# A change to a kernel

A Trainium2 kernel in Tile. Each change is traced through the code before it is run; then its result is given, and at the end why.

## The inputs

From the reference program:

~~~python
D_MODEL = 2048
BATCH = 1
SEQ = 256
DEPTH = 1
N_MIXERS = 2
N_META = 16
CONV_WIDTH = 31
HEAD_DIM = 64
N_HEADS = D_MODEL // HEAD_DIM
N_KV_HEADS = N_HEADS // 8
GROUP = N_HEADS // N_KV_HEADS
WINDOW = 128
BLOCK = 128
N_BUCKETS = 32
MAX_DISTANCE = 128
D_FF = ((8 * D_MODEL + 3 * 256 - 1) // (3 * 256)) * 256
QKV_WIDTH = (N_HEADS + 2 * N_KV_HEADS) * HEAD_DIM
RMS_EPS = 1e-6
LN_EPS = 1e-5
NEG_INF = -1e30
CHUNK = 64
FOX_HEADS = 8
FOX_HEAD_DIM = 128
FOX_WIDTH = FOX_HEADS * FOX_HEAD_DIM
Q_BLOCK = 128
FORGET_BIAS_INIT = 3.0
POOL_WINDOWS = (2, 4, 8, 16)
POOL_GROUPS = len(POOL_WINDOWS)
POOL_WIDTH = 1024
POOL_GROUP_DIM = POOL_WIDTH // POOL_GROUPS
N_BRANCHES = 2
IN_SPLITS = (
    FOX_WIDTH,
    2 * FOX_WIDTH,
    3 * FOX_WIDTH,
    3 * FOX_WIDTH + FOX_HEADS,
    3 * FOX_WIDTH + FOX_HEADS + POOL_WIDTH,
)
IN_COLS = 3 * FOX_WIDTH + FOX_HEADS + POOL_WIDTH + N_BRANCHES * D_MODEL
PEER_HEADS = 8
PEER_KEYS = 128
PEER_EXPERTS = PEER_KEYS * PEER_KEYS
def setup_inputs(seed=0):
    out = dict(first_inputs(seed))
    for name, value in second_inputs(seed + 1).items():
        if name != "x":
            out[name + "_2"] = value
    return out
def setup_inputs(seed=0):
    import zlib
    import numpy as np
    out = dict(_drawn_inputs(seed))
    spreads = {}
    factors = {'norm_ffn_post': 3.568,
     'norm1_g_2': 5.072,
     'q_norm_g_2': 8.0,
     'k_norm_g_2': 22.011,
     'pool_scale_2': 17.574,
     'norm2_g_2': 30.344}
    for name, (base, spread) in spreads.items():
        noise = np.random.default_rng([zlib.crc32(name.encode()), seed]).standard_normal(out[name].shape)
        drawn = base * np.exp(spread * noise) if base else spread * noise
        out[name] = jnp.asarray(drawn.astype(out[name].dtype))
    for name, factor in factors.items():
        out[name] = (out[name] * factor).astype(out[name].dtype)
    return out
~~~

## The kernel

This version passes the check below. Parts that the changes do not touch are left out, as marked.

~~~python
import numpy as np
from contextlib import ExitStack
import concourse.bass as bass
from concourse import mybir
F32 = mybir.dt.float32
F32R = mybir.dt.float32r
U32 = mybir.dt.uint32
AF = mybir.ActivationFunctionType
ALU = mybir.AluOpType
P = 128
D = 2048
KD = 16
T = 256
TM = 272
FSPL = 4
FM = 11
NB = 3
UB, UW = 8, 1024
# ... lines 19 to 24 stand in the diff
NPE = {15: 16}
NA, NB2 = 3, 2
MDMA = 11
KM = 4
# ... lines 29 to 43 stand in the diff
class Weights:
    def __init__(self, K, srcs):
        self.K, self.srcs = K, srcs
        self.loaded = self.done = 0
        self.gate = ()
        self.raw, self.hl = {}, {}
    def load_to(self, n, step=UW):
        while self.loaded <= min(n, len(self.srcs) - 1):
# ... lines 52 to 58 stand in the diff
        self.load_to(i)
        self.hl[i] = self.K.whl.tile([P, 2, UW], F32R, tag="hl", name=f"wh{i}")
        self.K.nc.scalar.activation(self.hl[i][:, 0], self.raw[i], AF.Copy)
    def split_to(self, n, prio=PRIO):
        nc = self.K.nc
        while self.done <= min(n, len(self.srcs) - 1):
            i = self.done
            self.load_to(i)
            if self.srcs[i][1]:
                r = self.raw[i]
                with self.K.tc.high_priority(offset=prio), ExitStack() as ctx:
                    for g in self.gate:
                        ctx.enter_context(self.K.tc.issue_after(g.ins))
# ... lines 72 to 78 stand in the diff
    def H(self, i, o, n=P):
        return self.hl[i][:, 0, o:o + n]
    def L(self, i, o, n=P):
        return self.hl[i][:, 1, o:o + n]
class Kern:
    def __init__(self, ctx, tc, A, out):
        self.tc, self.nc, self.A, self.out = tc, tc.nc, A, out
        pool = lambda name, bufs, **k: ctx.enter_context(tc.tile_pool(name=name, bufs=bufs, **k))
        self.pool = pool
        self.cst = pool("cst", 1)
        self.wraw = pool("wraw", NRAW)
        self.whl = pool("whl", NHL)
        self.tmp = pool("tmp", 3)
        self.small = pool("small", 2)
        self.psA = pool("psA", 5, space=bass.MemoryType.PSUM)
        self.psB = pool("psB", 3, space=bass.MemoryType.PSUM)
# ... lines 95 to 104 stand in the diff
        self.hooks = []
        self.held = None
# ... lines 107 to 119 stand in the diff
        self.hooks.append([n, f])
    def run_hooks(self, n=1):
        for x in self.hooks:
            x[0] -= n
        due = [x for x in self.hooks if x[0] <= 0]
        self.hooks = [x for x in self.hooks if x[0] > 0]
        for x in due:
            with self.tc.issue_after(self.mm.ins):
                x[1]()
    def flush_hooks(self):
# ... lines 130 to 138 stand in the diff
    def f_block(self, ps, t, o, x, first, last, turn=False, n=T):
        w = [(2 * n, self.W.H(t, o)), (n, self.W.L(t, o))]
        for i, (c, b) in enumerate(w[::-1] if turn else w):
            self.mm = self.nc.tensor.matmul(ps[:, :c], b, x[:, :c], start=first and i == 0, stop=last and i == 1)
        self.run_hooks()
    def s_block(self, ps, t, o, x, first, last, one, n=T):
        nc = self.nc
        nc.tensor.matmul(ps[:, :n], self.W.H(t, o), x[:, :n], start=first, stop=False)
        nc.tensor.matmul(ps[:, :n], self.W.L(t, o), x[:, :n], start=False, stop=False)
        self.mm = self.end = nc.tensor.matmul(ps[:, :n] if one else ps[:, n:2 * n], self.W.H(t, o), x[:, n:2 * n],
                                              start=False, stop=last)
        self.run_hooks()
    def join(self, out, ps, n=T, m=P):
        nc = self.nc
        t = self.tmp.tile([P, T], F32, tag="join", name=self.nm("join"))
        nc.scalar.activation(t[:m], ps[:m, n:2 * n], AF.Copy)
        nc.vector.tensor_tensor(out=out, in0=ps[:m, :n], in1=t[:m], op=ALU.add)
    def split(self, hl, x):
        nc = self.nc
        n = x.shape[-1]
        nc.scalar.activation(hl[:, :n], x, AF.Copy)
        nc.vector.tensor_tensor(out=hl[:, n:2 * n], in0=x, in1=hl[:, :n].bitcast(F32), op=ALU.subtract)
    def root(self, r, v, a, x, scale=1.0, bias=0.0):
# ... lines 162 to 174 left out
    def warm(self, ins, n):
        nc = self.nc
        with self.tc.issue_after(ins.ins) if ins else ExitStack():
            ps = self.psB.tile([P, 512], F32, tag="b", name=self.nm("warm"))
            for _ in range(n):
                mm = nc.tensor.matmul(ps[:, :P], self.ones, self.ones, start=True, stop=True)
        return mm
    def rms(self, r, ps, v=None):
        t = lambda: self.tmp.tile([P, 2 * TM], F32, tag="sq", name=self.nm("v"), bufs=2)[:, :r.shape[-1]]
        self.root(r, t() if v is None else v, t(), ps, 1.0 / D, 1e-6)
    def start_rms(self):
        nc = self.nc
        t = lambda: self.tmp.tile([P, 2 * TM], F32, tag="sq", name=self.nm("v"), bufs=2)[:, :T]
        r, a, ss = t(), t(), self.ss[:, :T]
        nc.scalar.activation(r, ss, AF.Abs_reciprocal_sqrt, scale=1.0 / D)
# ... lines 190 to 195 left out
    def sumsq(self, m, x, bias=0.0):
# ... lines 197 to 202 left out
        if m == KD - 1:
            with self.tc.issue_after(self.end.ins):
                self.ss = self.psB.tile([P, 512], F32, tag="b", name=self.nm("ss"))
# ... lines 206 to 218 left out
    def consts(self):
        nc, A = self.nc, self.A
# ... lines 221 to 223 left out
        self.ident = c.tile([P, P], F32, name="ident")
        self.iota = c.tile([P, P], F32, name="iota")
# ... lines 226 to 234 left out
    def stream(self):
        A = self.A
        s = []
        self.first = {}
        def put(a, hl=True):
            u = len(s)
            for c in range(0, 2048, UW):
                s.append((a[:, c:c + UW], hl))
            return u
        def add(name, aps, hl=lambda i: True, head=False):
# ... lines 245 to 267 left out
            self.gl_tile[m] = put(A["gl"][m])
# ... lines 269 to 271 left out
                    self.gl_tile[j] = put(A["gl"][j])
# ... lines 273 to 277 left out
        self.W = Weights(self, s)
    def w_in_split(self, i):
        return i in W_IN_SPLIT
    def conv_stage(self):
        nc, A, W = self.nc, self.A, self.W
        with ExitStack() as ctx:
# ... lines 284 to 286 left out
            hg = self.xp.tile([P, KD, TM], F32, tag="X", name="hg")
# ... lines 288 to 339 left out
            t0 = self.first["w_in"]
# ... lines 341 to 421 left out
            def moments(i):
# ... lines 423 to 425 left out
                for w, x in enumerate((conv[:, i], s2)):
                    if i <= MDMA:
                        nc.gpsimd.dma_start(out=wk["m"][w], in_=x, accum_op=ALU.add)
                    else:
                        mm = nc.tensor.matmul(mom[w], self.ones, x, start=False, stop=i == 15)
                return q, mm
            for i in range(16):
# ... lines 433 to 435 left out
                pg = product(2 * i + 1)
# ... lines 437 to 442 left out
                    t = self.xp.tile([P, 8192], F32, tag="X", name="work")
# ... lines 444 to 458 left out
            with self.tc.issue_after(x.ins), self.tc.issue_after(y.ins):
                mm = diagonal_taps(15)
# ... lines 461 to 476 left out
            def scale(k, w):
# ... lines 478 to 480 left out
            def silu_of(j):
                nc.scalar.activation(conv[:, j], conv[:, j], AF.Silu, bias=self.col("ln_b")[:, j:j + 1],
                                     scale=self.col("ln_g")[:, j:j + 1])
# ... lines 484 to 525 left out
    def gemm_f(self, name, nm, x, evac, kd=KD, first=False, last=False, mid=None):
        W = self.W
        t0 = self.first[name]
        m = 0
        xk = (lambda k: x[k // 12][:, k % 12]) if isinstance(x, list) else (lambda k: x[:, k])
        def ev(m, ps):
            if self.held is None:
                evac(m, ps)
            else:
                self.held.append(lambda: evac(m, ps))
# ... lines 536 to 577 left out
    def post(self, y, h, gpre, nhl):
        nc = self.nc
        rb = self.r2
        def scale(k, w):
# ... lines 582 to 591 left out
        with self.tc.high_priority(offset=3 * PRIO), self.tc.manual_schedule(engines=ORDERED):
            it = self.start_rms()
# ... lines 594 to 616 left out
        return self.xp.tile([P, KD, 2 * cols], F32R, tag="X", name=name)
    def run(self):
        nc, tc = self.nc, self.tc
        self.consts()
        self.stream()
        self.sq = self.cst.tile([P, T], F32, name="sq")
        self.r2 = self.cst.tile([P, T], F32, name="r2")
        silu = self.conv_stage()
        with ExitStack() as late:
            big = self.big = late.enter_context(tc.tile_pool(name="big", bufs=1, reuse_waits="tile"))
            self.ex = late.enter_context(tc.tile_pool(name="ex", bufs=1, reuse_waits="tile"))
            self.t2 = late.enter_context(tc.tile_pool(name="t2", bufs=2, reuse_waits="tile"))
            h = self.bp.tile([P, KD, T], F32, tag="B", name="h")
            nc.scalar.dma_start(h, self.A["hT"][:, :, TM - T:])
            y = big.tile([P, KD, T], F32, tag="C", name="y")
            self.ffn_stage(h, y, silu)
            mg, hd = self.mix_stage(self.n, h)
            h = big.tile([P, KD, T], F32, tag="C", name="h3")
            nc.scalar.dma_start(h, hd)
            xn, acc = self.out_stage(mg, h)
            self.drain()
# ... lines 638 to 646 stand in the diff
            self.expert_out(xn, acc)
    def row_scale(self, h, dst, wait, hold, v=None):
        nc, tc = self.nc, self.tc
        w = self.big.tile([P, 4, 2, T], F32, tag="A2", name=self.nm("sqs"))
        s = w[:, 0]
        nc.scalar.activation(s, h[:, :2], AF.Square)
        for k in range(2, KD, 2):
            t = w[:, 1 + k // 2 % 3]
            nc.scalar.activation(t, h[:, k:k + 2], AF.Square)
            with tc.issue_after(self.after[1].ins):
# ... lines 657 to 660 left out
        def sums():
            ps = self.psB.tile([P, 512], F32, tag="b", name=self.nm("ss"))
# ... lines 663 to 667 left out
        self.hook(wait, sums)
    def ffn_stage(self, h, y, silu):
        nc, big, r2 = self.nc, self.big, self.r2
        def ev_out(gpost, bias):
            def f(m, ps):
                if m == KD - 1:
                    b, g = self.col(bias)[:, m:m + 1], self.col(gpost)[:, m:m + 1]
                    self.sumsq(m, ps[:, :T], b)
                    nc.vector.tensor_scalar(y[:, m], ps[:, :T], b, g, op0=ALU.add, op1=ALU.mult)
                    return
                t = self.tmp.tile([P, T], F32, tag="join", name=self.nm("join"))
                nc.scalar.activation(t, ps[:, T:], AF.Identity, bias=self.col(bias)[:, m:m + 1])
                nc.vector.tensor_tensor(out=y[:, m], in0=ps[:, :T], in1=t, op=ALU.add)
                self.sumsq(m, y[:, m])
                nc.scalar.activation(y[:, m], y[:, m], AF.Copy, scale=self.col(gpost)[:, m:m + 1])
# ... lines 683 to 686 left out
        mid = big.tile([P, FM, 2 * T], F32R, tag="A", name="mid")
        st = {}
        def ev_gu(q):
            def f(m, ps):
                g = self.tmp.tile([P, T], F32, tag="gu", name=self.nm("gu"), bufs=4)
                self.join(g, ps)
                nc.vector.tensor_tensor(out=g, in0=g, in1=r2, op=ALU.mult)
                if m % 2 == 0:
                    nc.scalar.activation(g, g, AF.Silu)
                    st["g"] = g
                else:
                    nc.vector.tensor_tensor(out=g, in0=g, in1=st["g"], op=ALU.mult)
                    self.split(mid[:, m // 2], g)
            return f
        def ev_dn(q):
            def f(m, ps):
                if q == FSPL - 1 and m == KD - 1:
                    nc.vector.tensor_tensor(out=y[:, m], in0=ps[:, :T], in1=y[:, m], op=ALU.add)
                    self.sumsq(m, y[:, m])
                    nc.scalar.activation(y[:, m], y[:, m], AF.Copy, scale=self.col("ffn_post")[:, m:m + 1])
                    return
                t = self.tmp.tile([P, T], F32, tag="join", name=self.nm("join"))
                nc.scalar.activation(t, ps[:, T:], AF.Copy)
                if q == 0:
                    nc.vector.tensor_tensor(out=y[:, m], in0=ps[:, :T], in1=t, op=ALU.add)
                else:
                    nc.vector.tensor_tensor(out=t, in0=ps[:, :T], in1=t, op=ALU.add)
                    nc.vector.tensor_tensor(out=y[:, m], in0=y[:, m], in1=t, op=ALU.add)
                if q == FSPL - 1:
# ... lines 716 to 726 stand in the diff
            [P, T], F32, tag=tag, name=self.nm(tag), bufs=bufs)
        misc = self.col("misc")
        qkv = big.tile([P, 3, 8, T], F32, tag="A", name="qkv")
        ex = self.ex
        rc = ex.tile([P, 4, 16], F32, name="rc")
        nc.scalar.dma_start(rc, self.A["rc"])
        mask = ex.tile([P, 3 * P], F32, name="mask")
        nc.scalar.dma_start(mask, self.A["mask"])
        pbs = []
        for i in range(3):
            b = ex.tile([P, 16 + T], F32, name=f"pb{i}")
            nc.vector.memset(b[:, :16], 0.0)
            pbs.append(b)
# ... lines 740 to 756 left out
        raw = tmp("gu", 4)[:, :128].rearrange("p (k c) -> p k c", k=16)
# ... lines 758 to 765 left out
            def f(m, ps):
                dst = qkv[:, w, m]
                s = tmp("sqk", bufs=3)
                self.join(dst, ps)
                nc.scalar.activation(s, dst, AF.Square)
                nc.scalar.activation(dst, dst, AF.Copy, scale=gq[:, :1] if w == 0 else misc[:, 9:10])
                def sums():
                    if m == 0:
                        stat[w] = self.acc()
                    nc.tensor.matmul(stat[w][:8, :T], self.pick[:, 7 - m:15 - m], s, start=m == 0, stop=m == 7)
                    if m == 7:
                        finish[w]()
                self.hook(HS, sums)
            return f
        S = lambda nm: self.tmp.tile([P, T], F32, tag="gu", name=self.nm(nm), bufs=4)[:8]
# ... lines 781 to 786 left out
        def norm_q():
            r = inv_norm(0)
            def turn():
                ps = self.psB.tile([P, 512], F32, tag="b", name=self.nm("qt"))
                for c in range(2):
                    nc.tensor.transpose(ps[:, 8 * c:8 * c + 8], r[:, c * P:c * P + P], self.ident[:8, :8])
                lf["rq"] = ex.tile([P, 16], F32, name="rq")
                nc.scalar.activation(lf["rq"], ps[:, :16], AF.Copy)
# ... lines 795 to 803 left out
        def fetch(hd):
            cbs[hd] = self.t2.tile([P, 2, T], F32, tag="cb", name=self.nm("cb"), bufs=2)
# ... lines 806 to 815 left out
        def values():
            t0 = self.first["v"]
            for cc in range(2):
# ... lines 819 to 831 left out
                def ev(cc=cc, pss=pss):
                    for c in range(2):
                        nc.scalar.activation(v_tok[:, c, cc * 512:cc * 512 + 512], pss[c], AF.Copy,
                                             scale=r3c[:, c:c + 1])
# ... lines 836 to 838 left out
        def forget():
# ... lines 840 to 843 left out
            def ev():
# ... lines 845 to 864 left out
                cs = ex.tile([8, T], F32, name="csum2")
# ... lines 866 to 882 left out
        oh = {}
        def scores(hd, cb):
# ... lines 885 to 888 left out
            def soft():
# ... lines 890 to 896 left out
                st = self.small.tile([P, 4], F32, tag="sst", name=self.nm("sst"), bufs=3)
# ... lines 898 to 926 left out
        oh["o"] = big.tile([P, 8, 2 * T], F32R, tag="C", name="oT")
# ... lines 928 to 939 left out
        hd = self.dram.tile([P, KD, T], F32, name="hd")
# ... lines 941 to 945 left out
        gl = {}
        def ev_gl(m, ps):
            if m >= NGE:
                gl[m] = self.t2.tile([P, 3 * P], F32, tag="probT" if m % 2 else "prob", name=self.nm("gl"))[:, :T]
# ... lines 950 to 952 left out
        def mm_gl(m):
            t0 = self.gl_tile[m]
# ... lines 955 to 982 left out
        mg = [big.tile([P, 12, 2 * T], F32R, tag="A", name="mgA")]
        for m in range(16):
# ... lines 985 to 987 left out
            t0 = self.br_tile[m]
# ... lines 989 to 995 left out
            def ev_br(m=m, pss=pss):
# ... lines 997 to 1005 left out
                if m == 12:
                    mg.append(big.tile([P, 4, 2 * T], F32R, tag="A2", name="mgB"))
# ... lines 1008 to 1011 left out
    def out_stage(self, mg, h):
        nc = self.nc
        acc = self.bp.tile([P, 2, D], F32, tag="B", name="yacc")
        def ev(m, ps):
            if m < KD - 1:
                t = self.tmp.tile([P, T], F32, tag="join", name=self.nm("join"))
                self.join(t, ps)
            else:
                t = ps[:, :T]
            nc.vector.tensor_tensor(out=h[:, m], in0=h[:, m], in1=t, op=ALU.add)
            self.sumsq(m, h[:, m])
# ... lines 1023 to 1035 left out
        def scale(k, w):
# ... lines 1037 to 1039 left out
        with self.tc.high_priority(offset=3 * PRIO), self.tc.manual_schedule(engines=ORDERED):
            copy = [tr(0), tr(2)]
            it = self.start_rms()
# ... lines 1043 to 1069 left out
    def query_stage(self, xn):
        nc = self.nc
        pk = self.pq
        self.start_lists()
        keys = pk.tile([P, 16, P], F32, name="keys")
        nc.scalar.dma_start(keys, self.A["keys"])
        val = [pk.tile([P, 8, 2, 16], F32, name=f"val{c}") for c in range(2)]
        idx = [pk.tile([P, 8, 2, 16], U32, name=f"idx{c}") for c in range(2)]
# ... lines 1078 to 1080 left out
        self.sel = [self.pk.tile([P, 3, P], F32, name=f"sel{c}") for c in range(2)]
        NEG = -3.4e38
        def top16(v, i, s):
            t = self.tmp.tile([P, T], F32, tag="join", name=self.nm("tk"))[:, :s.shape[-1]]
            nc.vector.max(out=v[:, :8], in_=s)
            nc.vector.max_index(i[:, :8], v[:, :8], s)
            nc.vector.match_replace(out=t, in_to_replace=v[:, :8], in_values=s, imm_value=NEG)
            nc.vector.max(out=v[:, 8:], in_=t)
            nc.vector.max_index(i[:, 8:], v[:, 8:], t)
        def cand(hd, c):
            t = self.tmp.tile([P, T], F32, tag="gu", name=self.nm("cand"), bufs=4)
            nc.vector.tensor_tensor(out=t.rearrange("p (a b) -> p a b", a=16),
                                    in0=val[c][:, hd, 0].unsqueeze(2).to_broadcast([P, 16, 16]),
                                    in1=val[c][:, hd, 1].unsqueeze(1).to_broadcast([P, 16, 16]), op=ALU.add)
            top16(top[c][:, hd], pos[c][:, hd], t)
            if hd == 7:
                self.choose(c, val, idx, top, pos, idf)
        def ev(m, ps):
            hd, half = m // 2, m % 2
            q = self.tmp.tile([P, T], F32, tag="gu", name=self.nm("qT"), bufs=4)
            self.join(q, ps)
            def mm():
# ... lines 1103 to 1114 stand in the diff
        nc, pk = self.nc, self.pq
        U = lambda nm: pk.tile([P, P], U32, tag="ci", name=self.nm(nm), bufs=2)
        X = mybir.AxisListType.X
        def decode():
            nc.vector.tensor_copy(idf[c], idx[c])
            a, b = U("a"), U("b")
            p = pos[c].rearrange("p h s -> p (h s)")
            nc.vector.tensor_scalar(a, p, 4, None, op0=ALU.logical_shift_right)
            nc.vector.tensor_scalar(b, p, 15, None, op0=ALU.bitwise_and)
            ab = pk.tile([P, 2, P], F32, tag="ab", name=self.nm("ab"), bufs=2)
            nc.vector.tensor_copy(ab[:, 0], a)
# ... lines 1126 to 1133 stand in the diff
                out=t, in0=ab[:, w].rearrange("p (h s) -> p h s", h=8)[:, h0:h0 + 4].unsqueeze(3)
                .to_broadcast([P, 4, 16, 16]),
                in1=self.iota[:, :16].unsqueeze(1).unsqueeze(1).to_broadcast([P, 4, 16, 16]), op=ALU.is_equal)
            nc.vector.tensor_tensor(out=t, in0=t, in1=idf[c][:, h0:h0 + 4, w].unsqueeze(2).to_broadcast([P, 4, 16, 16]),
                                    op=ALU.mult)
            nc.vector.tensor_reduce(self.sel[c][:, w].rearrange("p (h s) -> p h s", h=8)[:, h0:h0 + 4], t, axis=X,
                                    op=ALU.add)
        def gates():
            g = self.sel[c][:, 2].rearrange("p (h s) -> p h s", h=8)
            nc.vector.tensor_tensor(out=g, in0=top[c], in1=top[c][:, :, 0:1].to_broadcast([P, 8, 16]), op=ALU.subtract)
            nc.scalar.activation(g, g, AF.Exp)
            def norm():
                s = pk.tile([P, 8], F32, tag="gsum", name=self.nm("gs"), bufs=2)
                nc.vector.tensor_reduce(s, g, axis=X, op=ALU.add)
# ... lines 1148 to 1221 stand in the diff
        self.eid = lp.tile([P, P], F32, name="eid")
        for x, a in ((self.tri, "tri"), (self.eid, "eid")):
            nc.scalar.dma_start(x, self.A[a])
# ... lines 1225 to 1242 stand in the diff
        nc.vector.tensor_tensor(out=f[:, 2], in0=b[:, 1], in1=f[:, 1], op=ALU.subtract)
        nc.vector.scalar_tensor_tensor(out=b[:, 1], in0=b[:, 0], scalar=-1.0, in1=f[:, 2], op0=ALU.mult,
                                       op1=ALU.subtract)
        nc.vector.tensor_scalar(f[:, 3], b[:, 1], 1.0, None, op0=ALU.add)
        for x in a:
            nc.vector.memset(x[:, :257], 0.0)
        def mm():
            x = w[:, :N]
            ps = [self.psB.tile([P, 512], F32, tag="b", name=self.nm("cls")) for _ in range(2)]
            nc.tensor.matmul(ps[0][:, :N], self.tri, x, start=True, stop=True)
            nc.tensor.matmul(ps[1][:, :N], self.ones, x, start=True, stop=True)
            nc.scalar.activation(r, ps[0][:, :N], AF.Copy)
            nc.scalar.activation(a[0][:, 257:], ps[1][:, :N - 1], AF.Copy)
            for i in range(9):
                scan(i)
            place()
# ... lines 1259 to 1262 left out
        def place():
# ... lines 1264 to 1268 left out
            nc.vector.scalar_tensor_tensor(out=self.more, in0=x[:1, 3 * NJ:3 * NJ + 1], scalar=P * E1 + 0.5,
                                           in1=y[:1, 1:2], op0=ALU.is_gt, op1=ALU.add)
            nc.vector.tensor_tensor(out=r, in0=r, in1=x, op=ALU.add)
            nc.vector.tensor_tensor(out=r, in0=r, in1=w[:, :N], op=ALU.mult)
            nc.vector.tensor_tensor(out=r[:, :2 * NJ], in0=r[:, :2 * NJ], in1=r[:, 2 * NJ:], op=ALU.add)
            nc.vector.tensor_tensor(out=r[:, :NJ], in0=r[:, :NJ], in1=r[:, NJ:2 * NJ], op=ALU.add)
            scatter()
        def scatter():
            U = lambda nm: self.pg.tile([P, NJ], U32, tag="ui", name=nm, bufs=3)
            n, q, k = U("n"), U("q"), U("k")
            v = b.rearrange("p k j -> p (k j)")
            nc.vector.tensor_copy(n, r[:, :NJ])
            nc.vector.tensor_scalar(q, n, 127, None, op0=ALU.bitwise_and)
            nc.vector.tensor_scalar(k, n, 7, None, op0=ALU.logical_shift_right)
            nc.vector.tensor_copy(v[:, :NJ], q)
            nc.vector.tensor_copy(v[:, NJ:], k)
# ... lines 1285 to 1314 stand in the diff
            self.gemm_f("U", U1, xn, ev_a)
            self.budget = 2.6
        else:
            self.gemm_f("U2", P - U1, xn, lambda j, ps: ev_a(j + U1, ps))
    def expert_out(self, xn, acc):
        nc, tc = self.nc, self.tc
        both = (0, 1)
        one = [(b, (0,), True) for b in range(S1)] + [(b, (1,), True) for b in range(E0, E1)]
        two = [(b, both, True) for b in range(S1, E0)]
        seq, k = [(j, both, False) for j in range(ND)], 0
        for i, x in enumerate(one):
            seq.append(x)
            m = (i + 1) * len(two) // len(one)
            seq += two[k:m]
            k = m
        rest = [(b, (0,), True) for b in range(E0, E1)] + [(b, both, True) for b in range(E1, NJ)] + \
# ... lines 1331 to 1346 stand in the diff
                b, cs, listed = x
# ... lines 1348 to 1356 stand in the diff
                    for o in range(0, D, UW):
                        h = self.whl.tile([P, 2, UW], F32R, tag="hl", name=self.nm("vh"))
                        nc.scalar.activation(h[:, 0], r[:, o:o + UW], AF.Copy)
                        z = nc.vector.tensor_tensor(out=h[:, 1], in0=r[:, o:o + UW], in1=h[:, 0].bitcast(F32),
                                                    op=ALU.subtract)
                        hl[x].append(h)
                return z
            def prepare_hidden(x):
                a, cs = ag.pop(x), slice(x[1][0], x[1][-1] + 1)
                m = vp.tile([P, 2, P], F32, tag="vm", name=self.nm("vm"), bufs=2)
                h = hid[x] = vp.tile([P, 2, 2, P], F32R, tag="hid", name=self.nm("hid"), bufs=3)
                with tc.high_priority(offset=PRIO):
                    nc.vector.tensor_tensor(out=m[:, cs], in0=a[:, cs, :P], in1=a[:, cs, P:], op=ALU.mult)
                    nc.scalar.activation(h[:, 0, cs], m[:, cs], AF.Copy)
                    nc.vector.tensor_tensor(out=h[:, 1, cs], in0=m[:, cs], in1=h[:, 0, cs].bitcast(F32),
                                            op=ALU.subtract)
# ... lines 1373 to 1376 left out
            def products(x, pss, first, last):
                for c in x[1]:
                    xh, xl = hid[x][:, 0, c], hid[x][:, 1, c]
                    for q in range(4):
                        w = hl[x][q // 2]
                        o = q % 2 * 512
                        ps = pss[c][q]
                        for i, (l, r) in enumerate(((xh, 0), (xh, 1), (xl, 0))):
                            nc.tensor.matmul(ps, l, w[:, r, o:o + 512], start=first[c] == x and i == 0,
                                             stop=last[c] == x and i == 2)
# ... lines 1387 to 1406 stand in the diff
                               for c in both]
# ... lines 1408 to 1414 stand in the diff
                pass
            v = nc.values_load(self.more, min_val=0, max_val=3)
            with tc.If(v > 0):
                for _ in run(rest):
                    pass
def build(tc, A, out):
    with ExitStack() as ctx:
        Kern(ctx, tc, A, out).run()
# ... lines 1423 to 1477 left out
def kernel(**inputs):
# ... lines 1479 to 1483 left out
    arrays, A = {}, {}
    for name, a in laid.items():
        arrays[f"in_{name}_dram"] = a
        A[name] = nc.dram_tensor(f"in_{name}_dram", a.shape, mybir.dt.from_np(a.dtype), kind="ExternalInput").ap()
# ... lines 1488 to 1492 left out
~~~

## The check

Each version is built for the chip and then run in the instruction-level simulator with its race detector on. The run must end, and the outputs must be finite and agree with the reference within bounds. A version can fail by a data race, a semaphore race, a deadlock, NaN or inf, wrong values, a read of memory that it has not written, or a refusal by the build. The simulator fills memory that was never written with NaN and refuses most reads of bytes that still belong to an earlier tile. Tile gives a tile its slot at its first write; tiles of one tag take their slots in the order in which the code first writes them, while other ready work may be reordered; a deadlock over slots is found when the kernel is built.

## Change 1, to the kernel above

~~~diff
--- before.py
+++ after.py
@@ -19,6 +19,7 @@
 NRAW, NHL, LOOK = 4, 7, 5
 NGE = 8
 PRIO, HPRIO = 700, 100
+DATA = mybir.DependencyInfo(mybir.DependencyClass.Sync, mybir.DependencyReason.DATA)
 ORDERED = {mybir.EngineType.DVE, mybir.EngineType.Activation}
 NUP, LAG = 4, 3
 NACT = [0, 0] + [8] * 13 + [0]
@@ -29,15 +30,13 @@
 SPE, SPL, SPM, HI, SPL2 = 65, 66, 67, 70, (68, 68, 68, 69, 70, 70, 70, 70)
 HG, HM, HS, HC2, HT, HV = 19, 38, 14, 6, 24, 8
 KS = 2
-CH, BU = 4, 3.8
+CH = 4
 U1 = 120
-ND = 4
+ND = 2
 NJ = 128 - ND
-S1, E0, E1 = 26, 79, 108
-NLS = 8
-GT = 32
-HG2, GP = 10, 32
+S1, E0, E1 = 27, 81, 110
 LV = 4, 3, 2, 2
+JF, JL, GP = ((37, 2), (67, 1.4)), 119, 16
 W_IN_SPLIT = range(4, 32, 2)
 COLS = ["mix_pre", "b_a", "b_g", "b_dw", "ln_g", "ln_b", "b_out", "mix_post",
         "ffn_pre", "ffn_post", "n1", "n2", "misc"]
@@ -52,7 +51,7 @@
             i = self.loaded
             r = self.K.wraw.tile([P, UW], F32, tag="raw", name=f"wr{i}")
             for o in range(0, UW, step):
-                self.K.nc.sync.dma_start(r[:, o:o + step], self.srcs[i][0][:, o:o + step])
+                self.last = self.K.nc.sync.dma_start(r[:, o:o + step], self.srcs[i][0][:, o:o + step])
             self.raw[i] = r
             self.loaded += 1
     def high(self, i):
@@ -72,7 +71,8 @@
                     if i not in self.hl:
                         self.high(i)
                     h = self.hl[i]
-                    nc.vector.tensor_tensor(out=h[:, 1], in0=r, in1=h[:, 0].bitcast(F32), op=ALU.subtract)
+                    self.split = nc.vector.tensor_tensor(out=h[:, 1], in0=r, in1=h[:, 0].bitcast(F32),
+                                                         op=ALU.subtract)
             self.done += 1
             if self.srcs[i][1]:
                 self.load_to(i + NRAW)
@@ -95,10 +95,13 @@
         self.dram = pool("dram", 1, space=bass.MemoryType.DRAM)
         self.xp = pool("xp", 1)
         self.bp = pool("bp", 1)
-        self.ag = self.dram.tile([2 * P * P, 2 * P], F32, name="ag")
-        self.agv = self.ag.rearrange("(c i j) t -> c i j t", c=2, i=P)
-        self.ls = [self.dram.tile([P * P, 1], F32, name=f"ls{k}") for k in range(NLS)]
-        self.side = []
+        self.ag = [self.dram.tile([P * P * 2 * P, 1], F32, name=f"ag{c}") for c in range(2)]
+        self.rows = [x.rearrange("(e t) o -> e (t o)", t=2 * P) for x in self.ag]
+        self.agv = [x.rearrange("(i j t) o -> i j (t o)", i=P, j=P) for x in self.ag]
+        self.ls = self.dram.tile([P * P, 1], F32, name="ls")
+        self.wrote = {}
+        self.plan = {}
+        self.side, self.late = [], []
         self.credit = 0
         self.budget = 2.6
         self.uid = 0
@@ -107,13 +110,15 @@
     def nm(self, s):
         self.uid += 1
         return f"{s}_{self.uid}"
-    def aside(self, cost, f):
-        self.side.append((cost, f))
+    def aside(self, cost, f, late=False):
+        (self.late if late else self.side).append((cost, f))
+    def next(self):
+        return (self.side or self.late).pop(0)
     def tick(self, t, prio=PRIO):
         self.W.split_to(t + LOOK, prio)
         self.credit = min(self.credit, 0) + self.budget
-        while self.side and self.credit > 0:
-            c, f = self.side.pop(0)
+        while (self.side or self.late) and self.credit > 0:
+            c, f = self.next()
             self.credit -= c
             f()
     def hook(self, n, f):
@@ -130,9 +135,9 @@
         while self.hooks:
             self.run_hooks(99)
     def drain(self):
-        while self.side or self.hooks:
-            while self.side:
-                self.side.pop(0)[1]()
+        while self.side or self.late or self.hooks:
+            while self.side or self.late:
+                self.next()[1]()
             self.flush_hooks()
     def acc(self):
         return self.psA.tile([P, 512], F32, tag="acc", name=self.nm("acc"))
@@ -638,9 +643,8 @@
         with ExitStack() as late:
             self.lp = late.enter_context(tc.tile_pool(name="lp", bufs=1, reuse_waits="tile"))
             with ExitStack() as ctx:
-                self.gctx, self.qctx = ctx, ExitStack()
-                self.pk = ctx.enter_context(tc.tile_pool(name="pk", bufs=1, reuse_waits="tile"))
-                self.pq = self.qctx.enter_context(tc.tile_pool(name="pq", bufs=1, reuse_waits="tile"))
+                self.pg = ctx.enter_context(tc.tile_pool(name="pg", bufs=1, reuse_waits="tile"))
+                self.pk = self.pq = ctx.enter_context(tc.tile_pool(name="pq", bufs=1, reuse_waits="tile"))
                 self.query_stage(xn)
                 self.expert_in(xn)
                 self.drain()
@@ -716,11 +720,27 @@
                     self.sumsq(m, y[:, m])
                     nc.scalar.activation(y[:, m], y[:, m], AF.Copy, scale=self.col("ffn_post")[:, m:m + 1])
             return f
+        self.zeros()
         for q in range(FSPL):
             self.gemm_f(f"gu{q}", 2 * FM, n, ev_gu(q), first=q == 0, mid=(lambda: self.row_scale(h, r2, HG, True)) if q == 0 else None)
             self.gemm_f(f"dn{q}", 16, mid, ev_dn(q), kd=FM, last=q == FSPL - 1)
         self.n = self.xnew("n3", T)
         self.post(y, h, "n1", self.n)
+    def zeros(self):
+        nc = self.nc
+        z = self.cst.tile([P, P], F32, name="zero")
+        nc.vector.memset(z, 0.0)
+        def put(c, j):
+            with self.tc.issue_after(self.W.last.ins):
+                if c < 2:
+                    x = nc.sync.dma_start(self.agv[c][:, j:j + GP, P:], z.unsqueeze(1).to_broadcast([P, GP, P]))
+                else:
+                    x = nc.sync.dma_start(self.ls.rearrange("(p b) o -> p (b o)", p=P), z)
+            self.wrote.setdefault(f"z{c}", []).append(x)
+        for c in range(2):
+            for j in range(0, P, GP):
+                self.aside(2.4, lambda c=c, j=j: put(c, j))
+        self.aside(2.4, lambda: put(2, 0))
     def mix_stage(self, n, h):
         nc, big, W, r3 = self.nc, self.big, self.W, self.r2
         tmp = lambda tag, bufs=3: (self.t2 if tag == "sqk" else self.tmp).tile(
@@ -1103,12 +1123,12 @@
                 ps = self.psB.tile([P, 512], F32, tag="b", name=self.nm("ss"))
                 for c in range(2):
                     nc.tensor.matmul(ps[:, c * P:c * P + P], q[:, c * P:c * P + P], keys[:, m], start=True, stop=True)
-                s = pk.tile([P, T], F32, tag="ss", name=self.nm("ss"), bufs=8)
-                nc.scalar.activation(s, ps[:, :T], AF.Copy)
                 for c in range(2):
-                    self.aside(1.1, lambda c=c: top16(val[c][:, hd, half], idx[c][:, hd, half], s[:, c * P:c * P + P]))
+                    s = pk.tile([P, P], F32, tag=f"ss{c}", name=self.nm("ss"), bufs=(5, 16)[c])
+                    nc.scalar.activation(s, ps[:, c * P:c * P + P], AF.Copy)
+                    self.aside(1.1, lambda c=c, s=s: top16(val[c][:, hd, half], idx[c][:, hd, half], s), c == 1)
                     if half == 1:
-                        self.aside(2.1, lambda c=c: cand(hd, c))
+                        self.aside(2.1, lambda c=c: cand(hd, c), c == 1)
             self.hook(13, mm)
         self.gemm_f("query", 16, xn, ev, first=True)
     def choose(self, c, val, idx, top, pos, idf):
@@ -1126,8 +1146,8 @@
             nc.vector.tensor_copy(ab[:, 1], b)
             for w in range(2):
                 for h0 in (0, 4):
-                    self.aside(3.6, lambda w=w, h0=h0: look(ab, w, h0))
-            self.aside(1.0, gates)
+                    self.aside(3.6, lambda w=w, h0=h0: look(ab, w, h0), c == 1)
+            self.aside(1.0, gates, c == 1)
         def look(ab, w, h0):
             t = pk.tile([P, 4, 16, 16], F32, tag="look", name=self.nm("look"))
             nc.vector.tensor_tensor(
@@ -1148,74 +1168,50 @@
                 r = pk.tile([P, 8], F32, tag="grcp", name=self.nm("gr"), bufs=2)
                 nc.vector.reciprocal(r, s)
                 nc.vector.tensor_tensor(out=g, in0=g, in1=r.unsqueeze(2).to_broadcast([P, 8, 16]), op=ALU.mult)
-                turn()
+                self.put_gates(c)
             norm()
-        def turn():
-            ps = self.psB.tile([P, 512], F32, tag="b", name=self.nm("selT"))
-            for w in range(3):
-                nc.tensor.transpose(ps[:, w * P:w * P + P], self.sel[c][:, w], self.ident)
-            st = self.pk.tile([P, 3, P], F32, name=f"selT{c}")
-            nc.scalar.activation(st.rearrange("p w t -> p (w t)"), ps[:, :3 * P], AF.Copy)
-            gh = self.pk.tile([P, 2, P], F32R, name=f"gh{c}")
-            self.split(gh.rearrange("p w t -> p (w t)"), st[:, 2])
-            gh = gh.bitcast(F32)
-            self.budget = BU
-            for t0 in range(0, P, 2):
-                self.aside(2.0, lambda t0=t0: self.gate_step(c, st, gh, t0))
-        self.aside(0.6, decode)
-    def gate_step(self, c, st, gh, t0):
-        nc, pk = self.nc, self.pk
-        if self.qctx:
-            self.qctx.close()
-            self.qctx = None
-            self.pg = self.gctx.enter_context(self.tc.tile_pool(name="pg", bufs=1, reuse_waits="tile"))
-        o1 = pk.tile([P, 2, P], F32R, tag="o1", name=self.nm("o1"), bufs=3)
-        oh = pk.tile([P, 2, P], F32, tag="oh", name=self.nm("oh"), bufs=3)
-        o2 = pk.tile([P, 2, 2, P], F32R, tag="o2", name=self.nm("o2"), bufs=3)
-        for w, o in enumerate((o1, oh)):
-            nc.vector.tensor_tensor(out=o, in0=self.iota.unsqueeze(1).to_broadcast([P, 2, P]),
-                                    in1=st[:, w, t0:t0 + 2].unsqueeze(2).to_broadcast([P, 2, P]), op=ALU.is_equal)
-        for u in range(2):
-            for w in range(2):
-                g = gh[:, w, t0 + u:t0 + u + 1]
-                if t0 % 8 == 6:
-                    nc.vector.tensor_scalar(o2[:, u, w], oh[:, u], g, None, op0=ALU.mult)
-                else:
-                    nc.scalar.activation(o2[:, u, w], oh[:, u], AF.Copy, scale=g)
-        def mm():
-            ps = self.psB.tile([P, 512], F32, tag="b", name=self.nm("g"))
-            for u in range(2):
-                nc.tensor.matmul(ps[:, u * 2 * P:(u + 1) * 2 * P], o1[:, u], o2[:, u].rearrange("p w j -> p (w j)"),
-                                 start=True, stop=True)
-            ev(ps)
-        def ev(ps):
-            if t0 % GT == 0:
-                self.gch = self.pg.tile([P, P, GT], F32, tag="gch", name=self.nm("gch"), bufs=2)
-            v = ps.rearrange("p (t w j) -> p t w j", t=2, w=2)
-            t = self.tmp.tile([P, 2, P], F32, tag="join", name=self.nm("gl"))
-            nc.scalar.activation(t, v[:, :, 1], AF.Copy)
-            nc.vector.tensor_tensor(out=self.gch[:, :, t0 % GT:t0 % GT + 2].rearrange("p j t -> p t j"),
-                                    in0=v[:, :, 0], in1=t, op=ALU.add)
-            if t0 % GT == GT - 2:
-                g = self.gch
-                end = c == 1 and t0 == P - 2
-                if end:
-                    use(g, 0)
-                    use(g, 64)
-                    self.classes()
-                self.side[:0] = [(0.1, lambda j=j: store(g, j)) for j in range(0, P, GP)] + [
-                    (1.5, lambda j=j: use(g, j)) for j in (0, 64) if not end]
-        def store(g, j):
-            nc.sync.dma_start(self.agv[c][:, j:j + GP, P + t0 + 2 - GT:P + t0 + 2], g[:, j:j + GP])
-        def use(g, j):
-            u = self.used[:, c, j:j + 64]
-            if t0 < GT:
-                nc.vector.tensor_reduce(u, g[:, j:j + 64], axis=mybir.AxisListType.X, op=ALU.add)
-            else:
-                r = self.pg.tile([P, 64], F32, tag="use", name=self.nm("use"), bufs=2)
-                nc.vector.tensor_reduce(r, g[:, j:j + 64], axis=mybir.AxisListType.X, op=ALU.add)
-                nc.vector.tensor_tensor(out=u, in0=u, in1=r, op=ALU.add)
-        self.hook(HG2, mm)
+        self.aside(0.6, decode, c == 1)
+    def write(self, key, x, others):
+        for k in others:
+            if self.wrote.get(k):
+                self.tc.declare_no_dep(x.ins, group=k, reason="other cells")
+        self.tc.add_to_no_dep_group(key, x.ins)
+        self.wrote.setdefault(key, []).append(x)
+    def behind(self, x, *keys):
+        for k in keys:
+            w = self.wrote[k]
+            for y in w[-8:] if k[0] in "gl" else w:
+                self.tc.add_manual_dep(x.ins, y.ins.name, DATA)
+        return x
+    def put_gates(self, c):
+        nc, lp = self.nc, self.lp
+        f = lp.tile([P, P], F32, name=f"cell{c}")
+        at = lp.tile([P, P], U32, name=f"cells{c}")
+        s = self.sel[c]
+        nc.vector.scalar_tensor_tensor(out=f, in0=s[:, 0], scalar=float(P), in1=s[:, 1], op0=ALU.mult, op1=ALU.add)
+        nc.vector.tensor_scalar(at, f, 2.0 * P, self.tok, op0=ALU.mult, op1=ALU.add)
+        for k in range(P):
+            x = nc.gpsimd.indirect_dma_start(self.ag[c], bass.IndirectOffsetOnAxis(ap=at[:, k:k + 1], axis=0),
+                                             s[:, 2, k:k + 1], None, compute_op=ALU.add)
+            hd = k // 16
+            self.behind(x, f"g{c}{hd - 1}" if hd else f"z{c}")
+            self.write(f"g{c}{hd}", x, (f"g{c}{hd}", f"a{c}"))
+        j, step = JF[c]
+        for p in range(P // GP):
+            self.plan.setdefault(j + int(step * p), []).append(lambda p=p: self.read_gates(c, p, j + int(step * p)))
+    def read_gates(self, c, p, j):
+        nc = self.nc
+        g = self.pg.tile([P, GP, P], F32, tag="gr", name=self.nm("gr"), bufs=3)
+        with self.tc.issue_after(self.W.last.ins):
+            x = nc.sync.dma_start(g, self.agv[c][:, p * GP:p * GP + GP, P:])
+        self.behind(x, f"g{c}7")
+        self.write(f"r{c}", x, (f"a{c}",))
+        def use():
+            with self.tc.issue_after(self.W.split.ins):
+                nc.vector.tensor_reduce(self.used[:, c, p * GP:p * GP + GP], g, axis=mybir.AxisListType.X, op=ALU.add)
+            if c == 1 and p == P // GP - 1:
+                self.classes()
+        self.plan.setdefault(j + (2 if c == 0 else 3), []).append(use)
     def start_lists(self):
         nc, lp = self.nc, self.lp
         self.tri = lp.tile([P, P], F32, name="tri")
@@ -1225,18 +1221,17 @@
         self.used = lp.tile([P, 2, P], F32, name="used")
         self.at = lp.tile([P, NJ], U32, name="at")
         self.more = lp.tile([1, 1], mybir.dt.int32, name="more")
-        self.lst = lp.tile([P, 2, P], U32, name="lst")
-        z = lp.tile([P, P], F32, name="zero")
-        nc.gpsimd.memset(z, 0.0)
-        for x in self.ls:
-            nc.gpsimd.dma_start(x.rearrange("(p b) o -> p (b o)", p=P), z)
+        self.lst = lp.tile([P, P], U32, name="lst")
+        self.lb = lp.tile([P, P], F32, name="lb")
+        self.tok = lp.tile([P, 1], F32, name="tok")
+        nc.vector.tensor_scalar(self.tok, self.eid[:, :1], 1.0 / P, float(P), op0=ALU.mult, op1=ALU.add)
     def classes(self):
         nc, N = self.nc, 4 * NJ
-        w = self.pg.tile([P, 4096], F32, tag="gch", name="order", bufs=2)
+        w, w2 = [self.pg.tile([P, 2048], F32, tag="gr", name=f"order{i}", bufs=3) for i in range(2)]
         f = w[:, :N].rearrange("p (k j) -> p k j", k=4)
         r = w[:, 512:512 + N]
-        a = [w[:, 1024 * (1 + i):1024 * (1 + i) + 256 + N] for i in range(2)]
-        b = w[:, 3072:3072 + 2 * NJ].rearrange("p (k j) -> p k j", k=2)
+        a = [w2[:, 1024 * i:1024 * i + 256 + N] for i in range(2)]
+        b = w[:, 1024:1024 + 2 * NJ].rearrange("p (k j) -> p k j", k=2)
         nc.vector.tensor_scalar(b, self.used[:, :, ND:], 0.0, None, op0=ALU.is_gt)
         nc.vector.tensor_tensor(out=f[:, 1], in0=b[:, 0], in1=b[:, 1], op=ALU.mult)
         nc.vector.tensor_tensor(out=f[:, 0], in0=b[:, 0], in1=f[:, 1], op=ALU.subtract)
@@ -1285,30 +1280,28 @@
             nc.vector.scalar_tensor_tensor(out=self.at, in0=v[:, :NJ], scalar=float(P), in1=v[:, NJ:], op0=ALU.mult,
                                            op1=ALU.add)
             for j in range(NJ):
-                nc.gpsimd.indirect_dma_start(self.ls[j % NLS],
-                                             bass.IndirectOffsetOnAxis(ap=self.at[:, j:j + 1], axis=0),
-                                             self.eid[:, ND + j:ND + j + 1], None)
+                x = nc.gpsimd.indirect_dma_start(self.ls, bass.IndirectOffsetOnAxis(ap=self.at[:, j:j + 1], axis=0),
+                                                 self.eid[:, ND + j:ND + j + 1], None)
+                self.behind(x, "z2")
+                self.write("l", x, ("l",))
+            self.behind(nc.gpsimd.dma_start(self.lb, self.ls.rearrange("(p b) o -> p (b o)", p=P)), "l")
+            self.plan.setdefault(JL, []).append(take)
+        def take():
+            with self.tc.issue_after(self.W.split.ins):
+                nc.vector.tensor_copy(self.lst, self.lb)
         self.hook(20, mm)
-    def read_lists(self, lb):
-        for k, x in enumerate(self.ls):
-            self.nc.gpsimd.dma_start(lb[:, k], x.rearrange("(p b) o -> p (b o)", p=P))
-    def sum_lists(self, lb):
-        nc = self.nc
-        n = NLS
-        while n > 2:
-            n //= 2
-            nc.vector.tensor_tensor(out=lb[:, :n], in0=lb[:, :n], in1=lb[:, n:2 * n], op=ALU.add)
-        nc.vector.tensor_tensor(out=lb[:, 0], in0=lb[:, 0], in1=lb[:, 1], op=ALU.add)
-        nc.vector.tensor_copy(self.lst[:, 0], lb[:, 0])
-        nc.vector.tensor_scalar(self.lst[:, 1], lb[:, 0], float(P * P), None, op0=ALU.add)
     def expert_in(self, xn, second=False, after=None):
         nc = self.nc
         def ev_a(j, ps):
             t = self.tmp.tile([P, T], F32, tag="gu", name=self.nm("a"), bufs=4)
             self.join(t, ps)
             nc.scalar.activation(t, t, AF.Gelu_apprx_tanh)
-            nc.scalar.dma_start(self.agv[:, :, j, :P].rearrange("c i t -> i c t"),
-                                t.rearrange("p (c t) -> p c t", c=2))
+            for c in range(2):
+                x = nc.scalar.dma_start(self.agv[c][:, j, :P], t[:, c * P:c * P + P])
+                self.write(f"a{c}", x, [f"g{c}{hd}" for hd in range(8)] + [f"a{c}", f"r{c}"])
+            for k in sorted(k for k in self.plan if k <= j):
+                for f in self.plan.pop(k):
+                    f()
             if after:
                 after(j)
         if not second:
@@ -1331,16 +1324,14 @@
             [(b, (1,), True) for b in range(S1)]
         with ExitStack() as ctx:
             vp = ctx.enter_context(tc.tile_pool(name="vp", bufs=1, reuse_waits="tile"))
-            lb = vp.tile([P, NLS, P], F32, name="lb")
-            self.read_lists(lb)
             vj = self.A["V"].rearrange("(i j) d -> j i d", j=P)
             raw, ag, hl, hid = {}, {}, {}, {}
-            rows = lambda c, b: bass.IndirectOffsetOnAxis(ap=self.lst[:, c, b:b + 1], axis=0)
+            rows = lambda b: bass.IndirectOffsetOnAxis(ap=self.lst[:, b:b + 1], axis=0)
             def fetch(x):
                 b, cs, listed = x
                 raw[x] = vp.tile([P, D], F32, tag="vr", name=self.nm("vr"), bufs=4)
                 if listed:
-                    nc.gpsimd.indirect_dma_start(raw[x], None, self.A["V"], rows(0, b))
+                    nc.gpsimd.indirect_dma_start(raw[x], None, self.A["V"], rows(b))
                 else:
                     nc.sync.dma_start(raw[x], vj[b])
             def fetch_hidden(x):
@@ -1348,9 +1339,11 @@
                 ag[x] = vp.tile([P, 2, 2 * P], F32, tag="vx", name=self.nm("vx"), bufs=4)
                 if listed:
                     for c in cs:
-                        nc.gpsimd.indirect_dma_start(ag[x][:, c], None, self.ag, rows(c, b))
+                        y = nc.gpsimd.indirect_dma_start(ag[x][:, c], None, self.rows[c], rows(b))
+                        self.behind(y, f"g{c}7", f"a{c}")
                 else:
-                    nc.sync.dma_start(ag[x], self.agv[:, :, b].rearrange("c i t -> i c t"))
+                    for c in cs:
+                        self.behind(nc.sync.dma_start(ag[x][:, c], self.agv[c][:, b]), f"g{c}7")
             def prepare_v(x):
                 r, hl[x] = raw.pop(x), []
                 with tc.high_priority(offset=PRIO):
@@ -1387,20 +1380,14 @@
                         if last[c] == x:
                             collect(ps, c, q)
                 del hid[x], hl[x]
-            def run(seq, known=-9):
+            def run(seq):
                 first = [[x for x in seq if c in x[1]][0] for c in both]
                 last = [[x for x in seq if c in x[1]][-1] for c in both]
                 n = len(seq)
                 for i in range(-LV[0], n):
                     for f, l in zip((fetch, fetch_hidden, prepare_hidden, prepare_v), LV):
-                        if 0 <= i + l < n and (i + l < known or i + LV[3] >= known):
-                            z = f(seq[i + l])
-                    if i + LV[3] == known - 1:
-                        with tc.issue_after(z.ins):
-                            self.sum_lists(lb)
-                        for f, l in ((fetch, LV[0]), (fetch_hidden, LV[1])):
-                            for k in range(known, i + l + 1):
-                                f(seq[k])
+                        if 0 <= i + l < n:
+                            f(seq[i + l])
                     if i == 0:
                         pss = [[self.acc() if 4 * c + q > 2 else
                                 self.psB.tile([P, 512], F32, tag="b", name=self.nm("out")) for q in range(4)]
@@ -1408,7 +1395,7 @@
                     if i >= 0:
                         products(seq[i], pss, first, last)
                     yield
-            it = run(seq, ND)
+            it = run(seq)
             self.expert_in(xn, True, lambda j: j >= P - LV[0] and next(it))
             self.drain()
             for _ in it:
~~~

### Trace

1. The diff in its order.
- Constants: adds `DATA`; drops `BU`, `NLS`, `GT` and `HG2`; sets `ND = 2` (so `NJ` is 126), `S1, E0, E1 = 27, 81, 110`, `JF`, `JL = 119`, `GP = 16`.
- `Weights`: keeps `last` (sync DMA) and `split` (DVE subtract).
- DRAM: `ag` becomes two flat [4194304, 1] tiles with views `rows` and `agv`; one `ls`; dicts `wrote` and `plan`.
- `aside` gets a second queue, `late`; `next` and `drain` serve both.
- Pools: `pg` and `pq` are open together, and `pk` is `pq`.
- `zeros`: tile `zero` in `cst`, 17 sync DMAs.
- Query: tags `ss0` (5 slots) and `ss1` (16), with c == 1 work sent to `late`.
- `turn` and `gate_step` go; `write`, `behind`, `put_gates` and `read_gates` come.
- Lists: `lst`, `lb`, `tok`; `classes` uses two 2048-element `gr` tiles.
- `expert_in`: one DMA per c, and `plan` served. `expert_out`: the `known` logic goes.

2. Names. `self.split` on `Weights` collides with no method there (`split_to`, `high`), and `Kern.split` is another object. The list `self.late` is apart from the local `late` in `run`. Uses of `NLS`, `GT`, `HG2`, `BU` and `read_lists` go in the same diff as far as printed. Closed.

3. Zeroing. `put(c, j)` for j = 0, 16, ..., 112 writes `agv[c][:, j:j+16, P:]`, [128,16,128], from `z` broadcast over 16. Eight DMAs per c cover every gate cell; `put(2, 0)` covers `ls`. A repeating source is allowed. Seventeen items at 2.4 against a budget of 2.6 take about 17 ticks, and `self.drain()` after `out_stage` empties any rest. `W.last` exists by then if a load has run, and the convolution stage loads weights. Closed.

4. Cell addresses. `eid[p, j]` must be p*128+j, because `eid[:, ND + j]` is what the lists store as expert number. So `tok` = p*128/128 + 128 = p+128. `f` = 128*i + j, and `at` = 256*f + 128 + p. The largest is 16383*256 + 255 = 4194303, below 2^24, so fp32 is exact and in bounds. In `agv` cell (i, j, 128+p) is the same number. Both sources are SBUF tiles on all 128 partitions. Closed.

5. Duplicates in an accumulating scatter. The Trainium skill's DMA page warns that a repeated index inside one DMA loses addends, and that accumulates in flight on the same bytes lose updates. Inside one DMA the 128 indices differ through p. Inside one head, k = 16*hd ... 16*hd+15 are 16 distinct candidate pairs for a token, so the cells differ. Two heads may pick one expert, so heads must be ordered: `self.behind(x, f"g{c}{hd - 1}" if hd else f"z{c}")`. Head 0 follows all eight zero DMAs.

6. `w[-8:]` names only the last 8 of a head's 16 DMAs. Are the first 8 covered? There are 8 software-DMA processors. If successive gpsimd DMAs rotate over them, the last 8 lie one on each, and a wait for that DMA's cumulative count needs all earlier increments of that semaphore too. For head 0, DMA 0 and DMA 8 share a lane, so the count after 8 includes 0. The loop in `put_gates` traces nothing else on gpsimd. Head 2 is after head 0 through head 1. The rotation is builder behaviour and is not printed, so this argument rests on it.

7. `write` drops edges among one head, and between gates and `a{c}`. Hidden values use the t columns :P and gates use P:, so the bytes are disjoint. The reads in `read_gates` take only P:, drop only `a{c}`, and keep `g{c}7`. Closed on actual bytes.

8. Readers of hidden values. Listed reads name `a{c}` in full. First trips of `run`: j=124 is i=-4, j=125 is i=-3, so `fetch_hidden(seq[0])`; j=126 takes seq[1]; j=127 takes seq[2], the first listed item, since `ND` = 2. `after(j)` comes after the writes of j=127, so all 128 writes are in `wrote`. The match is exact.

9. Dense reads name only `g{c}7`. Could the record of `a` for j=0 be hidden by a later whole-tensor scatter? Even so, `gu` has 4 slots: its reuse waits for that scalar DMA, the DVE or ScalarE work that follows feeds the weight splits, and sync loads reuse `raw` after those splits. By j=125 the write of j=0 or 1 is ordered before sync's read. Closed.

10. Plan timing. Side work is about 50 per c, 101 in all, or about 39 ticks at 2.6. That ends in early U, before j=37 if each output takes at least one tick. Reads for c=0 are at 37, 39, ..., 51, used two later. For c=1 they are at 67, 68, 69, 71, 72, 74, 75, 76, used three later. At 69 three `gr` tiles are live; use 0 at 70 frees one before the read at 71. The last use is at 79, then `classes`, whose `order` tiles take `gr` slots after it. `place` is reached through a hook of 20, so `take` at 119 follows. `fetch` of seq[2] is at j=126, after `lst` is written. Closed.

11. Work tiles. `w` holds 0..504, r to 1016 and b 1024..1276; `w2` holds a to 760 and 1784. All are under 2048. `memset` covers :257 of each a. The left-out lines of `place` could slice `w`; nothing printed shows it.

12. Query slots. `ss1` gets exactly 16 tiles for 16 slots. `ss0` has 5: c=0 work costs about 2.15 per m and is served first, so the backlog stays small. A `top16` needs no later score tile, so no cycle appears.

13. One `ls`. Four classes cover all NJ*128 = 16128 experts, each at its own rank, so addresses differ. Dropping edges inside "l" is safe; `lb` waits on the last 8, as in step 6, and unwritten columns 126 and 127 are zeros. With new `S1, E0, E1`, a miscount goes through `self.more` into `rest`.

14. Space. `pq`: keys 8192, val 2048, idx 2048, idf/top/pos about 4096, sel 3072, ss0 2560, ss1 8192, ci 1024, ab 2048, look 4096, sums 128: 37504. `pg`: 24576 + 1536 = 26112. `lp` about 5700. Common: X 34816 (if `cols` reaches 272), B 16384, raw 16384, hl 57344, tmp 11520: 136448. Together 205764 of about 212,800, leaving about 7,000 for `cst`, `small` and unseen tiles. Printed `cst` tiles (ident, iota, sq, r2, zero) take 3584, and ones with the columns would be a few KiB. It is tight and cannot be settled.

15. Weighing. The riskiest new accesses are the overlapping accumulates; they close on the per-head `behind` and distinct cells, subject to lane rotation. Residual doubts are space, the race detector's view of undeclared scatter edges, and manual edges from instructions inside `tc.If(v > 0)`. No printed line turns any of these into a failure. The forecast is a pass with moderate confidence.

Verdict before the run: it passes the check (chance of passing: 66 in 100).

### Result

The version passed the check. It also gave the right result on a Trainium2 chip.

## Why change 1 passed

A near version failed with a data race:

~~~text
RaceCondition: Single-core race (core 0)
WRITE(ag0_84) without proper synchronization with prior op WRITE(ag0_84) that updates DMASW0_49 to 160, but this WRITE only waited on DMASW0_49 >= 144. Both are SDMA packets (numbered per (queue, engine) ring, over the whole run, in the order their producers registered them): prior is packet #72 on SWDGE queue 0 (qPoolDynamic) engine 2; current is packet #75 on SWDGE queue 0 (qPoolDynamic) engine 2: same ring (engine 2), but no packet from #72 up to (not including) #75 carries DMB or WB, and a bit on the later packet itself orders nothing before it. Remedy: DMB or WB on the earlier packet (or  [cut]
[cut]
~~~

From that version to this one:

~~~diff
--- before.py
+++ after.py
@@ -1193,7 +1193,8 @@
         for k in range(P):
             x = nc.gpsimd.indirect_dma_start(self.ag[c], bass.IndirectOffsetOnAxis(ap=at[:, k:k + 1], axis=0),
-                                             s[:, 2, k:k + 1], None)
-            self.behind(x, f"z{c}")
-            self.write(f"g{c}", x, (f"g{c}", f"a{c}"))
+                                             s[:, 2, k:k + 1], None, compute_op=ALU.add)
+            hd = k // 16
+            self.behind(x, f"g{c}{hd - 1}" if hd else f"z{c}")
+            self.write(f"g{c}{hd}", x, (f"g{c}{hd}", f"a{c}"))
         j, step = JF[c]
         for p in range(P // GP):
@@ -1204,5 +1205,5 @@
         with self.tc.issue_after(self.W.last.ins):
             x = nc.sync.dma_start(g, self.agv[c][:, p * GP:p * GP + GP, P:])
-        self.behind(x, f"g{c}")
+        self.behind(x, f"g{c}7")
         self.write(f"r{c}", x, (f"a{c}",))
         def use():
@@ -1298,5 +1299,5 @@
             for c in range(2):
                 x = nc.scalar.dma_start(self.agv[c][:, j, :P], t[:, c * P:c * P + P])
-                self.write(f"a{c}", x, (f"g{c}", f"a{c}", f"r{c}"))
+                self.write(f"a{c}", x, [f"g{c}{hd}" for hd in range(8)] + [f"a{c}", f"r{c}"])
             for k in sorted(k for k in self.plan if k <= j):
                 for f in self.plan.pop(k):
@@ -1340,8 +1341,8 @@
                     for c in cs:
                         y = nc.gpsimd.indirect_dma_start(ag[x][:, c], None, self.rows[c], rows(b))
-                        self.behind(y, f"g{c}", f"a{c}")
+                        self.behind(y, f"g{c}7", f"a{c}")
                 else:
                     for c in cs:
-                        self.behind(nc.sync.dma_start(ag[x][:, c], self.agv[c][:, b]), f"g{c}")
+                        self.behind(nc.sync.dma_start(ag[x][:, c], self.agv[c][:, b]), f"g{c}7")
             def prepare_v(x):
                 r, hl[x] = raw.pop(x), []
~~~

The easiest place to break is two heads of one token choosing the same expert. Both scatters then address the same cell of `self.ag[c]`. Within one head, the 16 columns are distinct candidate pairs, and within one DMA `self.tok` makes the 128 addresses differ. Dropping the edges inside `g{c}{hd}` is therefore safe.

Across heads, `self.behind(x, f"g{c}{hd - 1}" if hd else f"z{c}")` adds a wait, and `compute_op=ALU.add` sums the two gates.

The near version kept all heads in one group, `g{c}`, whose mutual edges were dropped. It waited only for `z{c}` and wrote plainly. Its message shows a WRITE of `ag0_84` waiting for `DMASW0_49 >= 144` while the prior WRITE raises that semaphore to 160. Both packets sit on one ring, with nothing ordering #75 after #72. The message does not name the heads; a cell shared by two heads is likely.

The deciding rule comes from the Trainium skill's DMA page: the same queue does not order two DMAs, and an accumulate needs the earlier DMA's semaphore wait. The message agrees. By that page, adding without the wait could still lose a gate (not run). By the code, the plain write would keep only one of two gates even if ordered.

The trace in hindsight. The forecast was right. Steps 5 and 6 decided it: the per-head wait, and `w[-8:]` covering all 16 scatters of a head. 

Step 6 rested on an unprinted lane rotation. The pass is consistent with it, and the message's counts of 144 and 160 fit 16 per DMA on a cumulative semaphore. Step 9's chain through the `gu` slots and weight splits was partly a guess, and the pass does not show that this chain is what orders the dense reads. Step 11 rested on left-out lines of `place`, and step 14 on an incomplete space sum.

The result settles the space doubt, the race detector's view of the undeclared edges, and that the build accepts the manual edges inside `tc.If(v > 0)`. Whether the run entered that branch is not shown.

To carry over. When a change drops the tracked dependencies among indirect scatters, check which of them can address the same cell. Those need a completion wait between them, as well as an accumulate where the values are to be summed, and a wait on only the last few DMAs covers the earlier ones if it covers every lane.
